# A change to a kernel

A Trainium2 kernel in raw Bass. Each change is traced through the code before it is run; then its result is given, and at the end why.

## The inputs

From the reference program:

~~~python
D_MODEL = 1024
BATCH = 1
SEQ = 1024
DEPTH = 1
DEC_BATCH = 8
DEC_SEQ = 1
PAST_LEN = 8192
PAGE_SIZE = 128
D_MIX = D_MODEL
ATTN_WIDTH = D_MIX // 2
S5_WIDTH = D_MIX - ATTN_WIDTH
HEAD_DIM = 64
V_DIM = 2 * HEAD_DIM
N_HEADS = ATTN_WIDTH // V_DIM
ROT_DIM = HEAD_DIM // 4
ROPE_THETA = 500000.0
Q_BLOCK = 128
S5_GROUP = 16
S5_GROUPS = S5_WIDTH // S5_GROUP
S5_STATE = 64
N_GROUPS_MOE = 4
EXP_PER_GROUP = 8
N_EXPERTS = N_GROUPS_MOE * EXP_PER_GROUP
TOP_K_IN_GROUP = 2
D_EXPERT = D_MODEL // 4
PROJ_COLS = 2 * N_HEADS * HEAD_DIM * 2 + N_HEADS * V_DIM + S5_WIDTH
EPS = 1e-5
NEG_INF = -1e30
kernel_name = "hymba_diffattn_s5_hmoe_step"
~~~

The reference program's inputs, by name, type and shape:

~~~text
x_prompt: float32 [1, 1024, 1024]
x_sample: float32 [8, 1, 1024]
cache_k: float32 [1, 640, 128, 8, 64]
cache_v: float32 [1, 640, 128, 4, 128]
state_s5_re: float32 [1, 8, 32, 64]
state_s5_im: float32 [1, 8, 32, 64]
page_table: int32 [8, 64]
ln1_g: float32 [1, 1024]
w_in: float32 [1, 1024, 2048]
lambda_q1: float32 [1, 64]
lambda_k1: float32 [1, 64]
lambda_q2: float32 [1, 64]
lambda_k2: float32 [1, 64]
subln_g: float32 [1, 128]
s5_a_re: float32 [1, 32, 64]
s5_a_im: float32 [1, 32, 64]
s5_log_dt: float32 [1, 32]
s5_b_re: float32 [1, 32, 64, 16]
s5_b_im: float32 [1, 32, 64, 16]
s5_c_re: float32 [1, 32, 16, 64]
s5_c_im: float32 [1, 32, 16, 64]
s5_d: float32 [1, 512]
w_glu: float32 [1, 512, 512]
b_glu: float32 [1, 512]
w_out: float32 [1, 1024, 1024]
ln2_g: float32 [1, 1024]
w_router_group: float32 [1, 1024, 4]
b_router_group: float32 [1, 4]
w_router_expert: float32 [1, 4, 1024, 8]
b_router_expert: float32 [1, 4, 8]
w_gate: float32 [1, 32, 1024, 256]
w_up: float32 [1, 32, 1024, 256]
w_down: float32 [1, 32, 256, 1024]
ln_f_g: float32 [1024]
~~~

## The kernel

This version passes the check below. Parts that the changes do not touch are left out, as marked.

~~~python
import numpy as np
import concourse.bass as bass
from concourse import mybir
from contextlib import ExitStack
SEQ, NB, D = 1024, 8, 1024
TT = SEQ + NB
KD = D // 128
NT = SEQ // 128
H, HD, VD = 4, 64, 128
QKW = 2 * H * HD
PROJ = 4 * QKW
NPAGE, PG = 64, 128
# ... lines 13 to 19 left out
NROT = 8
# ... lines 21 to 27 left out
NE, EG, NG = 32, 8, 4
DE = D // 4
CAP = 128 - NB
MAXT = 52
# ... lines 32 to 40 left out
C_I8, C_I32, C_THR, C_TOK, C_VAL, C_TI = 688, 696, 728, 737, 746, 755
C_NH = C_TI + 128
C_END = C_NH + 1
# ... lines 44 to 68 left out
def streams():
# ... lines 70 to 109 left out
    S, C, T, O = [], [], [], []
# ... lines 111 to 145 left out
    fin += [(("pick1",), 0.0, [(("r", NT - 1), 0.5)]), (("pick2",), 0.0, [(("pick1",), 5.0)]),
            (("rank",), 3.1, [(("pick2",), 5.0)]), (("rt0",), 0.0, [(("rank",), 0.5)]), (("rt1",), 0.0, [(("rt0",), 9.0)]),
# ... lines 148 to 155 left out
def make_plan():
# ... lines 157 to 170 left out
    while True:
        heads = []
        for rank, k in enumerate(lists):
            if at[k] < len(lists[k]):
                unit, cost, after = lists[k][at[k]]
                if all(x in end for x, _ in after):
# ... lines 177 to 180 left out
                    heads.append((ready, rank, k))
# ... lines 182 to 184 left out
        ready, rank, k = min(soon, key=lambda x: x[1]) if soon else min(heads)
# ... lines 186 to 218 left out
def hymba_step(nc, io):
    f32, i32, u32 = mybir.dt.float32, mybir.dt.int32, mybir.dt.uint32
    ALU, ACT, AX = mybir.AluOpType, mybir.ActivationFunctionType, mybir.AxisListType.X
    MUL, ADD, SUB, MAX, MIN = ALU.mult, ALU.add, ALU.subtract, ALU.max, ALU.min
# ... lines 223 to 232 left out
    with ctx:
        def sb(name, shape, dt=f32):
            return ctx.enter_context(nc.sbuf_tensor(name, shape, dt))
        def sem(name):
            return ctx.enter_context(nc.semaphore(name))
        consts = sb("consts", [128, C_END])
        ident, ones = consts[:, C_ID:C_ID + 128], consts[:, C_ONE:C_ONE + 128]
        causal = consts[:, C_MASK:C_MASK + 128]
# ... lines 241 to 259 left out
        st = sb("st", [128, 32])
        arena = sb("arena", [128, 29304])
# ... lines 262 to 267 left out
        kT = region(0, H * SEQ, "p (h n) -> p h n", h=H)
        sq = region(0, 2 * TT, "p (s n) -> p s n", s=2)
        sumrow = region(2 * TT, TT)[0:1]
        diag = region(D, SEQ, "p (i n) -> p i n", i=NT)
# ... lines 272 to 280 left out
        rep = region(21632, SEQ)
        du = region(22656, QKW)[0:NB]
        ustage = [region(b, SEQ, "p (s c) -> p s c", s=CH) for b in (23808, 24896)]
# ... lines 284 to 314 left out
        x1 = region(0, (NT + 1) * D, "p (t n) -> p t n", t=NT + 1)
# ... lines 316 to 322 left out
        ids = sb("ids", [128, MAXT], u32)
        dst = sb("dst", [128, MAXT], u32)
        idc = sb("idc", [128, 8], u32)
        rows = sb("rows", [NB, 2], u32)
        wts = sb("wts", [128, 2, NT + 1])
        plan_t = sb("plan_t", [1, MAXT + 2], i32)
        R = [region(b, SEQ, "p (t n) -> p t n", t=NT) for b in (21504, 22528)]
        TO = [region(b, NT * MAXT, "p (t n) -> p t n", t=NT) for b in (23552, 23968)]
# ... lines 331 to 333 left out
        WX = [region(21504, 6144), ringf[:, 0:6144], region(9216, 6144), xmf[:, 0:6144]]
        Wgu = [w[:, 0:4096].rearrange("p (k n) -> p k n", k=KD) for w in WX]
        Wdn = [w[:, 4096:6144].rearrange("p (k n) -> p k n", k=2) for w in WX]
        hg = [qpad[:, :, :, :].rearrange("p h b n -> p (h b n)"), ringf[:, 6144:7168]]
        hgT = [x.rearrange("p (k n) -> p k n", k=KD) for x in (region(28280, 1024), xmf[:, 6144:7168])]
# ... lines 339 to 346 stand in the diff
        WA = ctx.enter_context(nc.psum_tensor("WA", [128, 512 * BANKS], f32))
        W = [WA[:, 1024 * i:1024 * i + 1024] for i in range(3)]
        ps_full = [sem(f"ps_full{i}") for i in range(BANKS)]
        ps_free = [sem(f"ps_free{i}") for i in range(BANKS)]
        s_cst, s_lamv, s_lam = sem("s_cst"), sem("s_lamv"), sem("s_lam")
        s_wk = [sem(f"s_wk{k}") for k in range(KD)]
        s_xk = [sem(f"s_xk{k}") for k in range(KD)]
        s_pg = [sem(f"s_pg{k}") for k in range(RING // QP)]
        s_pgfree = sem("s_pgfree")
        s_tab = sem("s_tab")
        s_sq, s_sqread, s_xg, s_rstd, s_rep = sem("s_sq"), sem("s_sqread"), sem("s_xg"), sem("s_rstd"), sem("s_rep")
        s_dq, s_drope, s_dst, s_qbd = sem("s_dq"), sem("s_drope"), sem("s_dst"), sem("s_qbd")
        s_u = sem("s_u")
        s_k, s_q, s_v, s_kr, s_qr, s_kT, s_qT = (sem(x) for x in (
            "s_k", "s_q", "s_v", "s_kr", "s_qr", "s_kT", "s_qT"))
        s_kst = [sem(f"s_kst{n}") for n in range(2)]
        s_vst = sem("s_vst")
        s_mx, s_exp, s_comb, s_ATs, s_att = sem("s_mx"), sem("s_exp"), sem("s_comb"), sem("s_ATs"), sem("s_att")
        s_ms, s_rs = sem("s_ms"), sem("s_rs")
        s_mix = sem("s_mix")
        s_score, s_evac, s_nk, s_m1, s_mT, s_mrep, s_mb, s_nb, s_pexp = (sem(x) for x in (
            "s_score", "s_evac", "s_nk", "s_m1", "s_mT", "s_mrep", "s_mb", "s_nb", "s_pexp"))
        s_l, s_lP, s_ptw, s_pv, s_o4, s_aP, s_ad, s_ad2, s_dmix = (sem(x) for x in (
            "s_l", "s_lP", "s_ptw", "s_pv", "s_o4", "s_aP", "s_ad", "s_ad2", "s_dmix"))
        s_ust = [sem(f"s_ust{n}") for n in range(2)]
        s_dve5, s_act5, s_ld5, s_uz, s_u5, s_Td, s_h0, s_dk = (sem(x) for x in (
            "s_dve5", "s_act5", "s_ld5", "s_uz", "s_u5", "s_Td", "s_h0", "s_dk"))
        s_pA, s_pB, s_pt5, s_ks, s_Xs, s_scan, s_sqy, s_gx, s_g5, s_y5, s_yst = (sem(x) for x in (
            "s_pA", "s_pB", "s_pt5", "s_ks", "s_Xs", "s_scan", "s_sqy", "s_gx", "s_g5", "s_y5", "s_yst"))
        s_zt, s_mix2, s_wl, s_wo, s_x1 = (sem(x) for x in ("s_zt", "s_mix2", "s_wl", "s_wo", "s_x1"))
        s_xo, s_sq2, s_h2, s_h2T = (sem(x) for x in (
            "s_xo", "s_sq2", "s_h2", "s_h2T"))
        s_hst = [sem(f"s_hst{n}") for n in range(2)]
        s_fx = sem("s_fx")
        s_rexp, s_rex2, s_oh, s_lst, s_route = (sem(x) for x in ("s_rexp", "s_rex2", "s_oh", "s_lst", "s_route"))
        m_w = [sem(f"m_w{n}") for n in range(4)]
        m_hg = [sem(f"m_hg{n}") for n in range(2)]
        m_st = [sem(f"m_st{n}") for n in range(2)]
        m_sd = [sem(f"m_sd{n}") for n in range(2)]
        m_T, m_hT, m_gu, m_th, m_he, m_heT, m_heS, m_y, m_ys = (sem(x) for x in (
# ... lines 387 to 393 stand in the diff
            p, n = SPOT[key][0:2]
            return WA[:, 512 * p:512 * p + 512 * n]
        def filled(*key):
            return ps_full[SPOT[key][0]], SPOT[key][2]
        def full_sem(*key):
            return ps_full[SPOT[key][0]]
        def free_sem(*key):
            return ps_free[SPOT[key][0]]
# ... lines 402 to 410 left out
        def _(sp):
            sp.dma_start(ptab[:, :], io["page_table"]).then_inc(s_tab, 16)
            for k in range(KD):
                sp.dma_start(xm[:, k, :], io["xT"][k, :, :]).then_inc(s_xk[k], 16)
                for n, w in enumerate((w_q, w_k, w_v, w_u)):
                    sp.dma_start(w[:, k, :], io["w_in"][n, k, :, :]).then_inc(s_wk[k], 16)
            sp.wait_ge(s_tab, 16)
            page_regs = [ctx.enter_context(sp.register(f"page{j}")) for j in range(GRP)]
            def eight(cache, first, unit, half):
                sp.load(page_regs, ptab[0:1, bass.ds(first, GRP)])
                pages = [sp.snap(x, min_val=0, max_val=POOL - 1) for x in page_regs]
                for n, j in enumerate((0, 2, 4, 6, 1, 3, 5, 7)):
                    if n % QP == 0:
                        sp.wait_ge(s_pgfree, unit * PARTS + (n // QP + 1))
                    sp.dma_start(ring[:, GRP * half + j, :], cache[bass.ds(pages[j], 1), :, :]
                                 .rearrange("a p n -> p (a n)")).then_inc(s_pg[PARTS * half + n // QP], 16)
            with sp.Fori(0, NPASS) as x:
                with sp.Fori(0, TURNS) as t:
# ... lines 429 to 432 left out
                with sp.Fori(0, SPP) as y:
                    with sp.Fori(0, TURNS) as t:
# ... lines 435 to 437 left out
            def weights(e, v):
                sp.dma_start(Wgu[v], io["w_gu"][e, :, :, :].rearrange("a p k n -> p (a k) n")).then_inc(m_w[v], 16)
                sp.dma_start(Wdn[v], io["w_dn"][e, :, :, :].rearrange("a p k n -> p (a k) n")).then_inc(m_w[v], 16)
            sp.wait_ge(s_route, 1)
            weights(slice(0, 1), 0)
            sp.wait_ge(s_pgfree, RING // QP + NB * 2 * NPAGE // QP)
            weights(slice(1, 2), 1)
            sp.wait_ge(*filled("o", NT))
            weights(slice(2, 3), 2)
            weights(slice(3, 4), 3)
            n4 = sp.value_load(plan_t[0:1, MAXT:MAXT + 1], min_val=NE // 4, max_val=MAXT // 4)
            with sp.Fori(1, n4) as q:
                for v in range(4):
# ... lines 451 to 462 stand in the diff
                    sp.dma_start(io["y_s"], x1[0:NB, NT, :]).then_inc(f_st, 16)
            sp.wait_ge(f_st, 16 * (NT + 1))
        @block.gpsimd
        def _(gp):
            gp.dma_start(consts[:, :], io["consts"]).then_inc(s_cst, 16)
# ... lines 468 to 479 left out
            def root(x, key):
                gp.wait_ge(s_ms, POW[key] + 1)
                gp.tensor_tensor(x, x, consts[0:x.shape[0], C_NH:C_NH + 1].to_broadcast(list(x.shape)), ALU.pow).then_inc(s_rs, 1)
            def O(i, h):
                if h == H - 1:
                    root(st[:, 24:28], ("O", i, h))
            def dout():
                root(st[0:32, 30:31], ("dout",))
# ... lines 488 to 550 left out
            def ld1():
                gp.wait_ge(s_yst, 16 * (CH + 1) * NQ)
                for n in range(NQ):
                    gp.dma_start(yT[:, n, 0:SEQ], io["y5_scratch"][n, :, :, :].rearrange("p s c -> p (s c)"))\
                        .then_inc(s_wl, 16)
                    gp.dma_start(yT[:, n, SEQ:TT], io["ys_scratch"][n, :, :]).then_inc(s_wl, 16)
# ... lines 557 to 560 left out
            def ld3():
# ... lines 562 to 566 left out
                for i in range(NT):
                    gp.dma_start(x1[:, i, :], io["x_p"][i, :, :]).then_inc(s_x1, 16)
                gp.dma_start(x1[0:NB, NT, :], io["x_s"]).then_inc(s_x1, 16)
            def hn(i):
                root(st[:, 28 + i % 2:29 + i % 2], ("hn", i))
# ... lines 572 to 575 left out
            def gather(q, v):
                gp.indirect_dma_start(hg[v % 2][0:CAP, :], None, io["h2_scratch"],
                                      bass.IndirectOffsetOnAxis(ap=idc[0:CAP, v:v + 1], axis=0))\
                    .then_inc(m_hg[v % 2], 16)
            def scatter(q, v):
                gp.wait_ge(m_ys, 4 * q + (v + 1))
                gp.dma_start(io["y_dec"][bass.ds(4 * NB * q + NB * v, NB), :], yb[v % 2][CAP:128, :]).then_inc(m_sd[v % 2], 16)
                gp.indirect_dma_start(io["y_scratch"], bass.IndirectOffsetOnAxis(ap=idc[0:CAP, 4 + v:5 + v], axis=0),
                                      yb[v % 2][0:CAP, :], None).then_inc(m_st[v % 2], 16)
# ... lines 585 to 601 left out
                gather(0, v)
            n3 = gp.value_load(plan_t[0:1, MAXT + 1:MAXT + 2], min_val=NE // 4 - 1, max_val=MAXT // 4 - 1)
            with gp.Fori(0, n3) as q:
                for v in range(4):
                    scatter(q, v)
                    gather(q + 1, v)
# ... lines 608 to 623 stand in the diff
                gp.wait_ge(s_ust[n], 32)
                gp.wait_ge(s_hst[n], 16 * (NT // 2))
                gp.wait_ge(s_kst[n], 16 * (NT // 2))
            gp.wait_ge(s_vst, 16 * NT)
        @block.scalar
        def _(act):
            def stats():
                for k in range(KD):
                    act.wait_ge(s_xk[k], 16)
                    if k >= 2:
                        act.wait_ge(s_sqread, k - 1)
                    act.activation(sq[:, k % 2, :], xm[:, k, :], ACT.Square).then_inc(s_sq, 1)
            def dqkv():
                act.wait_ge(*filled("dp"))
                for n, out in enumerate((qk[0:NB, 0:QKW], qk[0:NB, QKW:2 * QKW], dv[:, :], du)):
                    act.activation(out, slot("dp")[32 * n:32 * n + NB, 0:QKW], ACT.Copy)
                act.drain().then_inc(free_sem("dp"), 1)
                act.drain().then_inc(s_dq, 1)
            def dprep():
                act.wait_ge(*filled("rep"))
                act.activation(rep, slot("rep")[:, :], ACT.Copy).then_inc(s_rep, 1)
                act.drain().then_inc(free_sem("rep"), 1)
            def k(i, f):
# ... lines 647 to 657 left out
                act.drain().then_inc(free_sem("k", i), 1)
            def kt(i):
# ... lines 660 to 664 left out
                act.drain().then_inc(free_sem("kT", i), 1)
            def v(i, f):
# ... lines 667 to 671 left out
                act.drain().then_inc(free_sem("v", i), 1)
            def q(i, f):
# ... lines 674 to 682 left out
                act.drain().then_inc(free_sem("q", i), 1)
            def qt(i):
# ... lines 685 to 688 left out
                act.drain().then_inc(free_sem("qT", i), 1)
            def S(i, h):
# ... lines 691 to 695 left out
                for c in range(2):
                    act.wait_ge(s_mx, 2 * n + c + 1)
                    act.activation(P[:, n % 2, c, 0:w], slot("S", i, h, c)[:, 0:w], ACT.Exp,
                                   bias=st[:, 4 * (n % 2) + c:4 * (n % 2) + c + 1], scale=HD ** -0.5,
                                   accum_out=st[:, 4 * (n % 2) + 2 + c:4 * (n % 2) + 3 + c])
                    act.drain().then_inc(free_sem("S", i, h, c), 1)
                    act.drain().then_inc(s_exp, 1)
            def T(i, h):
# ... lines 704 to 706 left out
                act.drain().then_inc(free_sem("AT", i, h), 1)
            def ot(i):
# ... lines 709 to 712 left out
                act.drain().then_inc(free_sem("oT", i), 1)
# ... lines 714 to 722 left out
            def m3(x):
                act.wait_ge(s_nb, x + 1)
                act.activation(sall[:, :, :], sall[:, :, :], ACT.Exp, bias=mrow[:, 1:2], scale=HD ** -0.5,
                               accum_out=mrow[:, 2:3])
                act.activation(snew[:, :], snew[:, :], ACT.Exp, bias=mrow[:, 1:2], scale=HD ** -0.5,
                               accum_out=mrow[:, 3:4])
                act.drain().then_inc(s_pexp, 1)
            def pt(x):
                for n in range(4):
                    act.wait_ge(*filled("PT", x, n))
                    act.activation(sall[:, n, :], slot("PT", x, n)[:, :], ACT.Copy)
                    act.drain().then_inc(free_sem("PT", x, n), 1)
                act.wait_ge(*filled("PTn", x))
                act.activation(ptn[:, :], slot("PTn", x)[0:NB, 0:128], ACT.Copy)
                act.drain().then_inc(free_sem("PTn", x), 1)
                act.drain().then_inc(s_ptw, 1)
            def s5a():
# ... lines 740 to 744 left out
                act.activation(r8, sm5[:, 1, :], ACT.Exp, scale=float(CH)).then_inc(s_act5, 1)
            def bP(n):
                act.wait_ge(*filled("pt", n))
                act.activation(PT5.rearrange("p m j q -> p (m j q)"), slot("pt", n)[:, :], ACT.Copy).then_inc(s_pt5, 1)
                act.drain().then_inc(free_sem("pt", n), 1)
            def bK(n):
# ... lines 751 to 756 left out
                act.drain().then_inc(free_sem("kk", n), 1)
            def bX(n, j):
# ... lines 759 to 761 left out
                act.drain().then_inc(free_sem("X", n, j), 1)
            def bY(n, y):
                act.wait_ge(*filled("Y", n, y))
                act.activation(ytile(y), ypsum(n, y), ACT.Square, scale=float(np.sqrt(0.044715))).then_inc(s_sqy, 1)
# ... lines 766 to 768 left out
            def glu(n, a):
# ... lines 770 to 780 left out
                act.drain().then_inc(free_sem("z", n, a), 1)
                act.drain().then_inc(s_zt, 1)
            def hn(i):
# ... lines 784 to 788 left out
                act.activation(h2[0:r, i % 2, :], x1[0:r, i, :], ACT.Square,
                               accum_out=st[0:r, 28 + i % 2:29 + i % 2]).then_inc(s_sq2, 1)
# ... lines 791 to 811 left out
            def store(q, v, first=False):
                act.wait_ge(m_y, 4 * q + (v + 1))
                if not (first and v < 2):
                    act.wait_ge(m_st[v % 2], 32 * q + 16 * (v // 2))
                    act.wait_ge(m_sd[v % 2], 32 * q + 16 * (v // 2))
                act.activation(yb[v % 2], W[1][:, :], ACT.Copy).then_inc(m_ys, 1)
            def step(q, v, first=False, last=False):
# ... lines 819 to 824 stand in the diff
            n3 = act.value_load(plan_t[0:1, MAXT + 1:MAXT + 2], min_val=NE // 4 - 1, max_val=MAXT // 4 - 1)
            tanh(0, 0)
            for v in range(4):
                step(0, v, first=True)
                if v == 2:
                    pick_last()
            with act.Fori(1, n3) as q:
                for v in range(4):
                    step(q, v)
            for v in range(4):
                step(n3, v, last=True)
            for n in range(2):
# ... lines 837 to 846 stand in the diff
                dve.drain().then_inc(s_ms, 1)
                dve.wait_ge(s_rs, POW[key] + 1)
            def mean_sq(out, in_, n):
                dve.tensor_scalar(out, in_, 1.0 / n, EPS, MUL, ADD)
            def root_wait(key):
                dve.wait_ge(s_rs, POW[key] + 1)
            def rotate(x, rows, tile):
                a = x.shape[-1] // HD
                v = x.rearrange("p (g d) -> p g d", d=HD)
                x1, x2 = v[:, :, 0:NROT], v[:, :, NROT:2 * NROT]
# ... lines 857 to 859 left out
                dve.tensor_tensor(t[0], x1, cos, MUL)
                dve.tensor_tensor(t[1], x2, sin, MUL)
                dve.tensor_tensor(t[2], x2, cos, MUL)
                dve.tensor_tensor(t[3], x1, sin, MUL)
                dve.drain()
                dve.tensor_tensor(x1, t[0], t[1], SUB)
                dve.tensor_tensor(x2, t[2], t[3], ADD)
                dve.drain()
            def lam():
# ... lines 869 to 876 left out
                dve.tensor_tensor(lamt[:, 4:5], lamt[:, 3:4], lamt[:, 2:3], SUB)
# ... lines 878 to 880 left out
            def stats():
# ... lines 882 to 887 left out
                dve.tensor_copy(sumrow[:, 0:SEQ], slot("ss")[0:1, :])
                dve.tensor_copy(sumrow[:, SEQ:TT], SC[0:1, 0:NB])
                dve.drain().then_inc(s_row, 1)
                dve.drain().then_inc(free_sem("ss"), 1)
                dve.memset(rstd[:, NT:NT + 1], 1.0)
                dve.scalar_tensor_tensor(wmap[:, 0:SPP, :].rearrange("p y h -> p (y h)"), consts[:, C_M1:C_M1 + SPP * H],
                                         lamt[:, 7:8], consts[:, C_M0:C_M0 + SPP * H], MUL, ADD)
# ... lines 895 to 901 left out
                dve.memset(st[:, :], 1.0)
# ... lines 903 to 916 left out
            def dprep():
# ... lines 918 to 927 left out
                dve.drain().then_inc(free_sem("dqt"), 1)
                dve.drain().then_inc(s_qbd, 1)
            def u(n, a, f):
# ... lines 931 to 940 left out
                dve.drain().then_inc(free_sem("u", n, a), 1)
# ... lines 942 to 951 left out
            def S(i, h):
                n, w = H * i + h, 128 * (i + 1)
                for c in range(2):
# ... lines 955 to 958 left out
                    dve.reduce_max(st[:, 8 + c:9 + c], S[:, 0:w], AX)
                    dve.drain()
                    dve.tensor_scalar(st[:, 4 * (n % 2) + c:4 * (n % 2) + c + 1], st[:, 8 + c:9 + c],
                                      -HD ** -0.5, None, MUL)
                    dve.drain().then_inc(s_mx, 1)
            def C(i, h):
                n, w = H * i + h, 128 * (i + 1)
                dve.wait_ge(s_exp, 2 * n + 2)
                l0, l1 = (st[:, 4 * (n % 2) + 2 + c:4 * (n % 2) + 3 + c] for c in range(2))
                r0, r1, cf = (st[:, 16 + 4 * (n % 2) + c:17 + 4 * (n % 2) + c] for c in range(3))
# ... lines 969 to 976 left out
            def O(i, h):
# ... lines 978 to 982 left out
                dve.tensor_scalar(o, slot("O", i, h)[:, 0:VD], st[:, 16 + 4 * (n % 2):17 + 4 * (n % 2)], None, MUL)
                dve.drain().then_inc(free_sem("O", i, h), 1)
                dve.tensor_tensor(rtf[:, 0:128], o, o, MUL)
                dve.drain()
                dve.reduce_sum(st[:, 24 + h:25 + h], rtf[:, 0:128], AX)
                dve.drain()
                if h == H - 1:
                    mean_sq(st[:, 24:28], st[:, 24:28], VD)
                    dve.drain().then_inc(s_ms, 1)
            def AN(i):
                root_wait(("O", i, H - 1))
                a = att.rearrange("p (h d) -> p h d", h=H)
                dve.tensor_tensor(a, a, st[:, 24:28].unsqueeze(2).to_broadcast([128, H, VD]), MUL)
                dve.drain().then_inc(s_att, 1)
            def m1(x):
# ... lines 998 to 1002 left out
                dve.tensor_tensor(snew[0:32, :], nkP, consts[0:32, C_NEG + NB * x:C_NEG + NB * x + NB], ADD)
# ... lines 1004 to 1038 left out
            def dout():
# ... lines 1040 to 1042 left out
                mean_sq(st[0:32, 30:31], slot("dss")[0:32, 0:1], VD)
                dve.drain().then_inc(s_ms, 1)
                dve.drain().then_inc(free_sem("dss"), 1)
            def dout2():
                root_wait(("dout",))
                dve.tensor_scalar(dg32, consts[0:32, C_ID:C_ID + 32], st[0:32, 30:31], None, MUL)
# ... lines 1049 to 1051 left out
                dve.drain().then_inc(free_sem("drep"), 1)
                dve.drain()
                dve.tensor_scalar(xm[:, 0:H, SEQ:TT], aD2[:, :, :], colw[:, 2 * KD:2 * KD + 1], None, MUL)
                dve.drain().then_inc(s_dmix, 1)
            def cmul(out, a, b, t, neg_im=False):
# ... lines 1057 to 1061 left out
                dve.tensor_tensor(out[0], out[0], t[0], SUB)
                if neg_im:
                    dve.scalar_tensor_tensor(out[1], out[1], -1.0, t[1], MUL, SUB)
# ... lines 1065 to 1182 left out
            def bH(n):
# ... lines 1184 to 1194 left out
                dve.tensor_tensor(X[0], B, X[0], SUB)
# ... lines 1196 to 1207 left out
                dve.tensor_tensor(X[0], X[0], A, SUB)
# ... lines 1209 to 1224 left out
            def bG(n, y):
                dve.wait_ge(s_g5, 2 * n + y + 1)
                dve.scalar_tensor_tensor(ytile(y), ytile(y), 1.0, ypsum(n, y), ADD, MUL).then_inc(s_y5, 1)
                dve.drain().then_inc(free_sem("Y", n, y), 1)
            def glu(n, a):
# ... lines 1230 to 1232 left out
                if n < 4:
                    out = xm[:, 4 + n, 0:SEQ].rearrange("p (c s) -> p s c", s=CH)[:, 4 * a:4 * a + 4, :]
                    y = yT[:, n, 512 * a:512 * a + 512].rearrange("p (s c) -> p s c", s=4)
                    t3 = t.rearrange("p (s c) -> p s c", s=4)
                else:
                    t = t[:, 0:4 * NB]
                    out, y, t3 = xm[:, 4:8, SEQ:TT], yT[:, :, SEQ:TT], t.rearrange("p (k b) -> p k b", k=4)
# ... lines 1240 to 1243 left out
            def out_(i, a=1, f=1):
# ... lines 1245 to 1247 left out
                if i < NT:
                    dve.wait_ge(*filled("o", i, a))
                    q = x1[:, i, 512 * a:512 * a + 512]
                    dve.tensor_tensor(q, q, slot("o", i, a)[:, :], ADD)
                    dve.drain().then_inc(free_sem("o", i, a), 1)
                else:
                    dve.wait_ge(*filled("o", i))
                    for c in range(4):
                        q = x1[0:NB, NT, 256 * c:256 * c + 256]
                        dve.tensor_tensor(q, q, slot("o", i)[32 * c:32 * c + NB, 0:256], ADD)
                    dve.drain().then_inc(free_sem("o", i), 1)
                if a == 1:
                    dve.drain().then_inc(s_xo, 1)
            def hn(i):
                dve.wait_ge(s_sq2, i + 1)
                mean_sq(st[:, 28 + i % 2:29 + i % 2], st[:, 28 + i % 2:29 + i % 2], D)
                dve.drain().then_inc(s_ms, 1)
            def hs(i):
                r = 128 if i < NT else NB
                root_wait(("hn", i))
                dve.tensor_scalar(h2[0:r, i % 2, :], x1[0:r, i, :], st[0:r, 28 + i % 2:29 + i % 2], None, MUL)
                dve.drain().then_inc(s_h2, 1)
            def hT(i):
                r = 128 if i < NT else NB
                dve.wait_ge(*filled("hT", i))
                if i == NT:
                    last = [x[:, :, CAP:128] for x in hgT]
                    dve.tensor_tensor(last[0], slot("hT", i)[:, :].rearrange("p (k n) -> p k n", k=KD)[:, :, 0:r],
                                      colw[:, KD:2 * KD].unsqueeze(2).to_broadcast([128, KD, r]), MUL)
                    dve.drain().then_inc(free_sem("hT", i), 1)
# ... lines 1278 to 1284 left out
                dve.drain().then_inc(free_sem("hT", i), 1)
                dve.drain().then_inc(s_h2T, 1)
            def r_(i):
# ... lines 1288 to 1290 left out
                dve.drain().then_inc(free_sem("r", i), 1)
# ... lines 1292 to 1297 left out
            T9, EQ = NT + 1, ALU.is_equal
            ex = rtf[:, 0:5 * T9].rearrange("p (t n) -> p t n", t=T9)
            over, incl, B, zero = (rtf[:, 64 + 32 * a:96 + 32 * a] for a in range(4))
            big, cmp_, iota = region(25184, 288), region(25472, (MAXT - NE) * NE), region(26112, MAXT)
            big8, OH8 = region(28056, 32), [region(28088 + 32 * c, 32) for c in range(2)]
            f9, gtop, gsum, t1, t2 = (small(T9) for _ in range(5))
            v4, ghot = small(T9, NG), small(T9, NG)
            el, v8, hot1, hot2 = (small(T9, EG) for _ in range(4))
            def wide(x, n, t=T9):
                return x.unsqueeze(2).to_broadcast([128, t, n])
            def row(c, n, t=T9):
                return consts[:, c:c + n].unsqueeze(1).to_broadcast([128, t, n])
            def first_max(x, n, top, v, hot, low):
# ... lines 1311 to 1313 left out
                dve.tensor_tensor(v, x, wide(top, n, m), EQ)
                dve.drain()
                dve.scalar_tensor_tensor(v, v, -8.0, row(C_I8, n, m), MUL, ADD)
# ... lines 1317 to 1319 left out
                dve.tensor_tensor(hot, v, wide(low, n, m), EQ)
                dve.drain()
            def pick_a(lo, hi):
# ... lines 1323 to 1325 left out
                first_max(gl, NG, gtop[:, t], v4[:, t, :], ghot[:, t, :], f9[:, t])
                dve.tensor_tensor(ex[:, t, 0:NG], gl, wide(gtop[:, t], NG, m), SUB)
                b4 = (big[:, 0:256] if lo == 0 else big8).rearrange("p (t g e) -> p t g e", t=m, g=NG)
                dve.tensor_tensor(b4, els, ghot[:, t, :].unsqueeze(3).to_broadcast([128, m, NG, EG]), MUL)
# ... lines 1330 to 1332 left out
                first_max(el[:, t, :], EG, t1[:, t], v8[:, t, :], hot1[:, t, :], f9[:, t])
            def pick_b(lo, hi):
# ... lines 1335 to 1338 left out
                dve.tensor_tensor(ex[:, t, NG], t2[:, t], t1[:, t], SUB)
                dve.drain().then_inc(s_rexp, 1)
                gh4 = ghot[:, t, :].unsqueeze(3).to_broadcast([128, m, NG, EG])
                for c, hot in enumerate((hot1, hot2)):
# ... lines 1343 to 1345 left out
            def pick_w(lo, hi):
# ... lines 1347 to 1349 left out
                dve.tensor_scalar(t1[:, t], ex[:, t, NG], 1.0, None, ADD)
                dve.drain()
                dve.tensor_tensor(gsum[:, t], gsum[:, t], t1[:, t], MUL)
                dve.drain()
                dve.reciprocal(wts[:, 0, t], gsum[:, t])
                dve.drain()
                dve.tensor_tensor(wts[:, 1, t], wts[:, 0, t], ex[:, t, NG], MUL)
# ... lines 1357 to 1359 left out
            def pick2():
# ... lines 1361 to 1367 left out
                dve.tensor_tensor(iota, row(C_TI, MAXT, 1)[:, 0, :], consts[:, C_TOK:C_TOK + 1].to_broadcast([128, MAXT]), ADD)
                dve.drain()
                dve.scalar_tensor_tensor(iota, row(C_TI, MAXT, 1)[:, 0, :], 127.0, iota, MUL, ADD)
                dve.drain()
                dve.tensor_scalar(iota, iota, float(2 * SEQ + 1), None, ADD)
            def pick_rows():
                for c in range(2):
                    dve.tensor_tensor(big8, OH8[c], consts[:, C_I32:C_I32 + NE], MUL)
                    dve.drain()
                    dve.reduce_sum(f9[:, NT:T9], big8, AX)
                    dve.drain()
                    dve.scalar_tensor_tensor(rows[:, c:c + 1], f9[0:NB, NT:T9], float(NB), consts[0:NB, C_TOK:C_TOK + 1], MUL, ADD)
                    dve.drain()
                dve.drain().then_inc(s_lst, 1)
# ... lines 1382 to 1388 stand in the diff
                    dve.drain()
                    dve.reduce_sum(out, big3, AX)
                    dve.drain()
                dve.tensor_tensor(c8t, wide(r8t, EG, NT), thr.to_broadcast([128, NT, EG]), ALU.is_ge)
# ... lines 1393 to 1411 stand in the diff
                total = slot("rank")[:, 256:288]
                c8 = big[:, 0:256].rearrange("p (e m) -> p e m", m=EG)
                dve.tensor_tensor(c8, total.unsqueeze(2).to_broadcast([128, NE, EG]), thr.to_broadcast([128, NE, EG]),
                                  ALU.is_gt)
                dve.drain()
                dve.reduce_sum(over, c8, AX)
                dve.drain()
                dve.tensor_tensor_scan(incl, zero, over, 0.0, ADD, ADD)
                dve.drain()
                dve.scalar_tensor_tensor(B, incl, float(NE - 1), over, ADD, SUB)
# ... lines 1422 to 1433 stand in the diff
                cm = cmp_.rearrange("p (k e) -> p k e", k=X)[0:1]
                te = rtf[0:1, 256:256 + MAXT + 2]
                n5 = X // 4
                dve.tensor_tensor(cm, incl[0:1, :].unsqueeze(1).to_broadcast([1, X, NE]), k16, ALU.is_le)
                dve.tensor_copy(te[:, 0:NE], consts[0:1, C_I32:C_I32 + NE])
                dve.tensor_scalar(zero[0:1, 0:n5], consts[0:1, C_I8:C_I8 + n5], 4.0, None, MUL)
                dve.drain()
                dve.reduce_sum(te[:, NE:MAXT], cm, AX)
                dve.tensor_tensor(zero[0:1, 8:8 + n5], incl[0:1, NE - 1:NE].to_broadcast([1, n5]), zero[0:1, 0:n5], ALU.is_gt)
                dve.drain()
                dve.tensor_scalar(te[:, NE:MAXT], te[:, NE:MAXT], float(NE - 1), None, MIN)
                dve.reduce_sum(te[:, MAXT:MAXT + 1], zero[0:1, 8:8 + n5], AX)
                dve.drain()
                dve.tensor_scalar(te[:, MAXT + 1:], te[:, MAXT:MAXT + 1], float(NE // 4 - 1), None, ADD)
                dve.tensor_scalar(te[:, MAXT:MAXT + 1], te[:, MAXT:MAXT + 1], float(NE // 4), None, ADD)
# ... lines 1449 to 1451 left out
                got, e52, d52 = slot("ids")[:, 0:MAXT], big[:, 0:MAXT], big[:, 64:64 + MAXT]
                dve.scalar_tensor_tensor(e52, got, 0.0, iota, EQ, MUL)
# ... lines 1454 to 1456 left out
                dve.tensor_scalar(e52, d52, float(SEQ), -float(SEQ), ALU.is_ge, MUL)
                dve.tensor_copy(dst[:, :], d52)
                dve.drain()
                dve.tensor_tensor(e52, e52, d52, ADD)
                dve.drain()
                dve.tensor_scalar(ids[:, :], e52, float(SEQ - 1), None, MIN)
# ... lines 1463 to 1468 stand in the diff
                                  .rearrange("p (k n) -> p k n", k=KD)[:, :, 0:CAP],
                                  colw[:, KD:2 * KD].unsqueeze(2).to_broadcast([128, KD, CAP]), MUL).then_inc(m_hT, 1)
            def turn0():
                scale(0, 0, slot("t0"))
                dve.drain().then_inc(free_sem("t0"), 1)
# ... lines 1474 to 1491 left out
            n3 = dve.value_load(plan_t[0:1, MAXT + 1:MAXT + 2], min_val=NE // 4 - 1, max_val=MAXT // 4 - 1)
# ... lines 1493 to 1504 left out
            with dve.Fori(1, n3) as q:
                for v in range(4):
                    silu(q, v)
                    scale(q, v + 2)
            for v in range(4):
# ... lines 1510 to 1539 stand in the diff
        @block.tensor
        def _(pe):
            def mm(out, lhsT, rhs, first=True, last=True, **kw):
                return pe.matmul(out, lhsT, rhs, start=first, stop=last, **kw)
            def stats():
                pe.nop().then_inc(s_pgfree, RING // QP)
                pe.wait_ge(s_cst, 96)
                for k in range(KD):
                    pe.wait_ge(s_sq, k + 1)
                    for out, c0, c1 in ((slot("ss")[:, 0:512], 0, 512), (slot("ss")[:, 512:SEQ], 512, SEQ),
                                        (SC[:, 0:NB], SEQ, TT)):
# ... lines 1551 to 1553 left out
                pe.nop().then_inc(full_sem("ss"), 1)
                pe.wait_ge(s_row, 1)
                for t in range(NT + 1):
                    cols = sumrow[:, 128 * t:128 * t + 128] if t < NT else sumrow[:, SEQ:TT]
# ... lines 1558 to 1560 left out
            def dqkv():
                pe.wait_ge(s_xg, KD)
                vacant(pe, "dp")
                for k in range(KD):
                    pe.wait_ge(s_wk[k], 64)
                    for n, w in enumerate((w_q, w_k, w_v, w_u)):
                        last = mm(slot("dp")[32 * n:32 * n + NB, 0:512], xm[:, k, SEQ:TT], w[:, k, :], k == 0, k == KD - 1)
# ... lines 1568 to 1623 left out
                    last.then_inc(full_sem("S", i, h, c), 1)
# ... lines 1625 to 1647 left out
            def landed(x, unit, half, p):
                pe.wait_ge(s_pg[PARTS * half + p], 16 * QP * (SPP * UPB * x + unit // 2 + 1))
            def K(x, t, g, y, p):
# ... lines 1651 to 1655 left out
                landed(x, 2 * SPP * t + SPP * g + y, y % 2, p)
# ... lines 1657 to 1668 left out
                pe.nop().then_inc(s_pgfree, 1)
# ... lines 1670 to 1681 left out
            def pt(x):
                pe.wait_ge(s_pexp, x + 1)
                for n in range(4):
# ... lines 1685 to 1689 left out
                    if n == 0:
                        pe.wait_ge(s_l, 2 * x + 1)
                        mm(lP, consts[:, C_SUM:C_SUM + 128], mrow[:, 2:3]).then_inc(s_lP, 1)
                vacant(pe, "PTn", x)
                pe.transpose(slot("PTn", x)[0:NB, 0:128], snew[:, :], ident).then_inc(full_sem("PTn", x), 1)
            def Vv(x, y, r, g, p):
# ... lines 1696 to 1703 left out
                landed(x, SPP * UPB + UPB * y + 2 * r + g, g, p)
# ... lines 1705 to 1735 left out
            def bK(n):
                pe.wait_ge(s_pB, n + 1)
                vacant(pe, "kk", n)
                for j in range(JQ):
                    for e in range(2):
                        p = slice(64 * e, 64 * e + 64)
                        c = 512 * e + 128 * j
                        for m, C in enumerate((CLr, CLn)):
# ... lines 1744 to 1824 left out
            def rank_():
                pe.wait_ge(s_oh, 1)
                vacant(pe, "rank")
                rank = slot("rank")[:, 0:288]
# ... lines 1829 to 1834 left out
                last.then_inc(full_sem("rank"), 1)
# ... lines 1836 to 1851 left out
            def turn0():
# ... lines 1853 to 1855 left out
                pe.nop().then_inc(full_sem("t0"), 1)
# ... lines 1857 to 1899 left out
            n3 = pe.value_load(plan_t[0:1, MAXT + 1:MAXT + 2], min_val=NE // 4 - 1, max_val=MAXT // 4 - 1)
# ... lines 1901 to 1943 left out
def layout(x):
# ... lines 1945 to 1952 left out
    consts, rope = constants()
# ... lines 1954 to 1988 left out
    io = {k[3:]: nc.dram_tensor(k, v.shape, mybir.dt.from_np(v.dtype), kind="ExternalInput").ap()
          for k, v in arrays.items()}
    for k, shape in OUTS.items():
        io[k] = nc.dram_tensor(f"out_{k}", shape, mybir.dt.float32, kind="ExternalOutput").ap()
    for k, shape in SCRATCH.items():
        io[k] = nc.dram_tensor(k, shape, mybir.dt.float32, kind="Internal").ap()
# ... lines 1995 to 2004 left out
~~~

## The check

Each version is built for the chip and then run in the instruction-level simulator with its race detector on. The run must end, and the outputs must be finite and agree with the reference within bounds. A version can fail by a data race, a semaphore race, a deadlock, NaN or inf, wrong values, a read of memory that it has not written, or a refusal by the build. The simulator fills memory that was never written with NaN and refuses most reads of bytes that still belong to an earlier tile.

## Change 1, to the kernel above

~~~diff
--- before.py
+++ after.py
@@ -339,8 +339,9 @@
         yb = [region(15360 + 1024 * s, 1024) for s in range(2)]
         tg, he, heT_ = ([region(17408 + 512 * a + 256 * s, 256) for s in range(2)] for a in range(3))
         lnf = region(19456, D)
-        yg = [[w[:, 2048 * s + 1024 * c:2048 * s + 1024 * c + 1024] for c in range(2)]
-              for w in (WX[2], WX[0], WX[3]) for s in range(3)]
+        yrow = [[w[:, 1024 * s:1024 * s + 1024] for w in ws for s in range(6)] for ws in ((WX[0], WX[1]), (WX[2], WX[3]))]
+        yg = [[yrow[c][i] for c in range(2)] for i in range(NT)] + [yrow[1][NT:NT + 2]]
+        FIN = [NT] + list(range(NT))
         SC = ctx.enter_context(nc.psum_tensor("SC", [128, 512], f32))
         OD = ctx.enter_context(nc.psum_tensor("OD", [128, 512], f32))
         nkP, mxT, mbP, lP = OD[0:32, 0:NB], OD[0:1, 128:256], OD[:, 256:257], OD[:, 257:258]
@@ -387,7 +388,7 @@
             "m_T", "m_hT", "m_gu", "m_th", "m_he", "m_heT", "m_heS", "m_y", "m_ys"))
         s_stored = sem("s_stored")
         s_row, s_col = sem("s_row"), sem("s_col")
-        f_g = s_xk + [sem("f_gd")]
+        f_g, f_g0 = s_xk + [sem("f_gd")], s_wk
         f_gf, f_x, f_sq, f_ms, f_rs, f_out, f_st = (sem(x) for x in (
             "f_gf", "f_x", "f_sq", "f_ms", "f_rs", "f_out", "f_st"))
         def slot(*key):
@@ -451,12 +452,12 @@
                     e = sp.value_load(plan_t[0:1, bass.ds(4 * q + v, 1)], min_val=0, max_val=NE - 1)
                     sp.wait_ge(m_y, 4 * q + (v - 3))
                     weights(bass.ds(e, 1), v)
-            sp.wait_ge(s_stored, 1)
-            for i in range(NT):
-                for c in range(2):
-                    sp.dma_start(yg[i][c], io["y_scratch"][SEQ * c + 128 * i:SEQ * c + 128 * i + 128, :]).then_inc(f_g[i], 16)
-            for i in range(NT + 1):
-                sp.wait_ge(f_out, i + 1)
+            for c, landed in enumerate((f_g0, f_g)):
+                sp.wait_ge(s_stored, c + 1)
+                for i in range(NT):
+                    sp.dma_start(yg[i][c], io["y_scratch"][SEQ * c + 128 * i:SEQ * c + 128 * i + 128, :]).then_inc(landed[i], 16)
+            for n, i in enumerate(FIN):
+                sp.wait_ge(f_out, n + 1)
                 if i < NT:
                     sp.dma_start(io["y_p"][i, :, :], x1[:, i, :]).then_inc(f_st, 16)
                 else:
@@ -608,16 +609,16 @@
             for v in range(4):
                 scatter(n3, v)
             gp.wait_ge(s_lst, 3)
-            gp.wait_ge(s_stored, 1)
+            gp.wait_ge(s_stored, 2)
             for c in range(2):
                 gp.indirect_dma_start(yg[NT][c][0:NB, :], None, io["y_dec"][0:NE * NB, :],
                                       bass.IndirectOffsetOnAxis(ap=rows[0:NB, c:c + 1], axis=0)).then_inc(f_g[NT], 16)
-            def inv_rms(i):
-                gp.wait_ge(f_ms, i + 1)
+            def inv_rms(n, i):
+                gp.wait_ge(f_ms, n + 1)
                 x = st[:, i:i + 1]
                 gp.tensor_tensor(x, x, consts[:, C_NH:C_NH + 1], ALU.pow).then_inc(f_rs, 1)
-            for i in range(NT + 1):
-                inv_rms(i)
+            for n, i in enumerate(FIN):
+                inv_rms(n, i)
             gp.wait_ge(s_dst, 48)
             gp.wait_ge(s_fx, 32 * NQ)
             for n in range(2):
@@ -819,6 +820,10 @@
                 turned(q, v)
                 if not (last and v == 3):
                     tanh(q, v + 1)
+                else:
+                    act.wait_ge(m_st[1], 32 * n3 + 16)
+                    act.wait_ge(m_st[0], 32 * n4)
+                    act.nop().then_inc(s_stored, 1)
                 store(q, v, first)
             act.wait_ge(s_route, 1)
             n4 = act.value_load(plan_t[0:1, MAXT:MAXT + 1], min_val=NE // 4, max_val=MAXT // 4)
@@ -837,10 +842,10 @@
                 act.wait_ge(m_st[n], 32 * n4)
                 act.wait_ge(m_sd[n], 32 * n4)
             act.nop().then_inc(s_stored, 1)
-            for i in range(NT + 1):
-                act.wait_ge(f_x, i + 1)
+            for n, i in enumerate(FIN):
+                act.wait_ge(f_x, n + 1)
                 r = 128 if i < NT else NB
-                act.activation(yb[i % 2][0:r, :], x1[0:r, i, :], ACT.Square, accum_out=st[0:r, i:i + 1]).then_inc(f_sq, 1)
+                act.activation(yb[n % 2][0:r, :], x1[0:r, i, :], ACT.Square, accum_out=st[0:r, i:i + 1]).then_inc(f_sq, 1)
         @block.vector
         def _(dve):
             def root(key):
@@ -1382,7 +1387,8 @@
             r8t, q8t, e8t, b8t, g8t = (x[:, 0:NT] for x in (f9, gtop, gsum, t1, t2))
             c8t, big3 = v8[:, 0:NT, :], big[:, 0:256].rearrange("p (t e) -> p t e", t=NT)
             thr = consts[:, C_THR + 1:C_THR + 9].unsqueeze(1)
-            def ranked(c, last_r):
+            tile_, row_, swap = [ghot[:, 0:NT, c] for c in range(2)], [ghot[:, 0:NT, 2 + c] for c in range(2)], v4[:, 0:NT, 0]
+            def ranked(c):
                 rank = slot("rank")[:, 0:256].rearrange("p (t e) -> p t e", t=NT)
                 for src, out in ((rank, r8t), (row(C_I32, NE, NT), e8t), (B.unsqueeze(1).to_broadcast([128, NT, NE]), b8t)):
                     dve.tensor_tensor(big3, OH[c], src, MUL)
@@ -1393,19 +1399,30 @@
                 dve.drain()
                 dve.reduce_sum(q8t, c8t, AX)
                 dve.drain()
-                dve.scalar_tensor_tensor(r8t, q8t, -float(CAP), r8t, MUL, ADD)
+                dve.scalar_tensor_tensor(row_[c], q8t, -float(CAP), r8t, MUL, ADD)
                 dve.tensor_scalar(g8t, q8t, 0.0, None, ALU.is_gt)
                 dve.tensor_tensor(e8t, e8t, q8t, ADD)
                 dve.drain()
                 dve.tensor_tensor(g8t, g8t, b8t, MUL)
                 dve.drain()
-                dve.tensor_tensor(e8t, e8t, g8t, ADD)
-                dve.drain()
-                dve.tensor_tensor(TO[c], row(C_TI, MAXT, NT), wide(e8t, MAXT, NT), EQ)
-                dve.tensor_scalar(g8t, consts[:, C_TOK:C_TOK + NT], float(SEQ * c + 1), None, ADD)
+                dve.tensor_tensor(tile_[c], e8t, g8t, ADD)
+                dve.drain()
+            def listed(c):
+                dve.tensor_tensor(TO[c], row(C_TI, MAXT, NT), wide(tile_[c], MAXT, NT), EQ)
+                dve.scalar_tensor_tensor(g8t, swap, float(SEQ - 2 * SEQ * c), consts[:, C_TOK:C_TOK + NT], MUL, ADD)
+                dve.drain()
+                dve.tensor_scalar(g8t, g8t, float(SEQ * c + 1), None, ADD)
                 dve.drain()
                 dve.tensor_tensor(TO[c], TO[c], wide(g8t, MAXT, NT), MUL)
-                dve.tensor_tensor(R[c], row(C_TI, 128, NT), wide(r8t, 128, NT), EQ)
+                dve.tensor_tensor(R[c], row(C_TI, 128, NT), wide(row_[c], 128, NT), EQ)
+                dve.drain()
+            def swapped():
+                dve.tensor_tensor(t1[:, 0:NT], wts[:, 1, 0:NT], wts[:, 0, 0:NT], SUB)
+                dve.drain()
+                dve.tensor_tensor(t1[:, 0:NT], t1[:, 0:NT], swap, MUL)
+                dve.drain()
+                dve.tensor_tensor(wts[:, 0, 0:NT], wts[:, 0, 0:NT], t1[:, 0:NT], ADD)
+                dve.tensor_tensor(wts[:, 1, 0:NT], wts[:, 1, 0:NT], t1[:, 0:NT], SUB)
                 dve.drain()
             def rt0():
                 dve.wait_ge(*filled("rank"))
@@ -1422,12 +1439,15 @@
                 dve.drain()
                 dve.tensor_tensor(B, B, consts[:, C_I32:C_I32 + NE], SUB)
                 dve.drain()
-                ranked(0, None)
+                ranked(0)
+                ranked(1)
+                dve.tensor_tensor(swap, tile_[0], tile_[1], ALU.is_gt)
+                dve.drain().then_inc(free_sem("rank"), 1)
+                listed(0)
                 dve.drain().then_inc(s_lst, 1)
             def rt1():
-                ranked(1, None)
+                listed(1)
                 dve.drain().then_inc(s_lst, 1)
-                dve.drain().then_inc(free_sem("rank"), 1)
             def lists():
                 X = MAXT - NE
                 k16 = consts[0:1, C_TI:C_TI + X].unsqueeze(2).to_broadcast([1, X, NE])
@@ -1463,6 +1483,7 @@
                 dve.drain().then_inc(free_sem("ids"), 1)
                 dve.tensor_copy(idc[:, 0:4], ids[:, 0:4])
                 dve.drain().then_inc(s_route, 1)
+                swapped()
             def scale(q, v, src=None):
                 dve.wait_ge(m_T, 4 * q + (v + 1))
                 dve.tensor_tensor(hgT[v % 2][:, :, 0:CAP], (W[0] if src is None else src)[:, :]
@@ -1510,30 +1531,37 @@
                 silu(n3, v, more=False)
                 if v < 2:
                     scale(n3, v + 2)
+            def weighted(i, c):
+                r = 128 if i < NT else NB
+                dve.scalar_tensor_tensor(x1[0:r, i, :], yg[i][c][0:r, :], wts[0:r, c, i:i + 1], x1[0:r, i, :], MUL, ADD)
+                dve.drain()
             def combine(i):
-                r = 128 if i < NT else NB
-                dve.wait_ge(f_g[i], 32 + (16 if i < NT else 0))
-                for c in range(2):
-                    dve.scalar_tensor_tensor(x1[0:r, i, :], yg[i][c][0:r, :], wts[0:r, c, i:i + 1],
-                                             x1[0:r, i, :], MUL, ADD)
-                    dve.drain()
+                dve.wait_ge(f_g[i], 32)
+                if i == NT:
+                    weighted(i, 0)
+                weighted(i, 1)
                 dve.drain().then_inc(f_x, 1)
-            def mean(i):
-                dve.wait_ge(f_sq, i + 1)
+            def mean(n):
+                i = FIN[n]
+                dve.wait_ge(f_sq, n + 1)
                 mean_sq(st[:, i:i + 1], st[:, i:i + 1], D)
                 dve.drain().then_inc(f_ms, 1)
-            def normed(i):
+            def normed(n):
+                i = FIN[n]
                 r = 128 if i < NT else NB
-                dve.wait_ge(f_rs, i + 1)
+                dve.wait_ge(f_rs, n + 1)
                 dve.scalar_tensor_tensor(x1[0:r, i, :], x1[0:r, i, :], st[0:r, i:i + 1], lnf[0:r, :], MUL, MUL)\
                     .then_inc(f_out, 1)
+            for i in range(NT):
+                dve.wait_ge(f_g0[i], 80)
+                weighted(i, 0)
             dve.wait_ge(f_gf, 16)
-            for i in range(NT + 1):
+            for n, i in enumerate(FIN):
                 combine(i)
-                if i >= 1:
-                    mean(i - 1)
-                if i >= 2:
-                    normed(i - 2)
+                if n >= 1:
+                    mean(n - 1)
+                if n >= 2:
+                    normed(n - 2)
             mean(NT)
             normed(NT - 1)
             normed(NT)
~~~

### Trace

1. The diff, in order.
- Buffers: `yg` is rebuilt from `yrow`; for tiles 0 to 7 slot c=0 lies in `WX[0]`, `WX[1]`, slot c=1 in `WX[2]`, `WX[3]`. `FIN` is [8,0,...,7].
- `f_g0 = s_wk`, a reused semaphore list.
- SP: the y loads are split into two rounds on `s_stored` 1 and 2; stores follow `FIN`.
- gpsimd: the decode gather waits for `s_stored` 2; `inv_rms` follows `FIN`.
- scalar: an early `s_stored` increment in `step(n3, 3, last=True)`; the Square loop follows `FIN`.
- vector: `ranked` is split into `ranked`/`listed`, with `tile_`, `row_`, `swap`; `free_sem("rank")` moves; `swapped()` follows `s_route`; `combine` is split.

2. Addresses. `WX[0]` is arena floats 21504 to 27648 and `WX[2]` is 9216 to 15360; `x1` ends at 9216 and `yb` starts at 15360. Each `yrow[c]` has 12 pieces of 1024. For c=0, i=0..5 fill `WX[0]` and i=6,7 use `ringf[0:2048]`. For c=1, i=0..5 fill `WX[2]` and i=6,7 use `xmf[0:2048]`. `yg[8]` is `yrow[1][8:10]`, `xmf[2048:4096]`. No two overlap, and `hg`, `hgT` start at 6144 of ring and xm.

3. Are `WX[0]` and `WX[1]` free at `s_stored` 1? The new wait is `act.wait_ge(m_st[0], 32 * n4)`. The plan gives n4 = n3+1 (`NE // 4` against `NE // 4 - 1`). Each group adds 32 to `m_st[0]`, from v=0 and v=2, so the value needs the last group's v=2 scatter. That scatter follows `m_ys` 4·n3+3, which follows `m_y` 4·n3+3, after PE's products for v=0,1,2. The weights in `WX[0]`, `WX[1]` are spent; v=3 reads `WX[3]`.

4. Can those waits hang? Store(n3,2) ran in the previous `step`. gpsimd's tail issues scatters 0, 1, 2 before waiting for `m_ys` 4·n3+4, so both counts come without store(n3,3). `m_st[1]` at 32·n3+16 is v=1; v=3 cannot help fill it, since its store comes after. The names `n3`, `n4` are bound in the enclosing function before the first `step` call, and the branch is reached only with `last`.

5. Do rows 0..1023 of `y_scratch` have all their data while the v=3 scatter of the last tile is still to come? That depends on the swap. `B` becomes exclusive overflow + 31 − e, so an overflow entry gets tile e+q+31+excl−e = 32+excl+(q−1), and a first one gets e. These are the processing positions 4q+v.
`swap` is 1 where `tile_[0] > tile_[1]`. `listed(0)` gives tok+1+1024·swap; `listed(1)` gives tok+1025−1024·swap. So the smaller tile of each token goes to the lower half. The two experts of a token differ, hence the tiles differ, and the last tile can hold only upper-half entries. Example: tiles 40 and 3, swap=1, values tok+1025 and tok+1. Correct.

6. Padding: an empty place takes `iota`, at least 2049, so its destination is at or beyond row 2048. The last scatter touches no row under 1024. Would a race check count the indirect write as the whole tensor? Printed scatters v=0 and v=1 use different semaphores with no wait for the first one's completion between them, and the Trainium skill's DMA page says DMAs on one queue are not ordered by the queue. A whole-tensor rule without queue order would object to that pair as well. How the detector resolves indices is not printed; this stays the main doubt.

7. Lifetime of the new temporaries. `ghot` columns 0..3 over `0:NT` hold tiles and rows; `v4[:, 0:NT, 0]` holds swap. `ghot` is last needed for the one-hots in `pick_b`, before rank. The decode pick uses index NT only, by its `t` slices. `ranked` writes `v8`, `f9`, `gtop`, `gsum`, `t1`, `t2`, `big`, none of them these.

8. `swapped()` runs after `s_route`, and SP then loads `WX[0]`, up to 27648. Could `small` lie there? Its definition is left out. Its printed demand is 5·9+2·36+4·72 = 405 floats, and 27648+405 = 28053, just under `big8` at 28056. That fits a place past `WX[0]`, and `iota` ending at 26164 does not rule out another. The line is unseen, but the sizes favour safety.

9. Is `wts` for 0..NT complete before `swapped`? The call of `pick_w(0, NT)` is left out. Units `pick1` and `pick2` precede `rank`, and on scalar only `pick_last` is placed in the expert loop, which points to an early call for the prefill. Then `t1 = (w1−w0)·swap`, w0+t1, w1−t1 exchange the weights, drained between dependent lines. Column NT is untouched, which suits the decode rows, whose lists are not swapped.

10. `free_sem("rank")` now rises in `rt0` after `ranked(1)`. `listed` reads `tile_`, `row_`, `swap` and consts, not the bank; `total` was read earlier. `s_lst` still rises once per unit, with `R[c]` and `TO[c]` drained. `R[0]` formerly was written before `ranked(1)` read `OH[1]`; now later, so nothing is exposed.
The moved PSUM reads in `ranked(1)` sit ahead of that drained increment. Strided `tile_`, `row_`, `swap` are ordinary free-dimension SBUF operands.

11. Semaphore counts. `s_wk[k]` receives four weight loads, 64, and PE waits for 64; one more load gives 80, the new wait. `s_xk[i]` has 16 plus one load, 32. `f_gd` has two gathers, 32. The old 48 was 16+32, so the arithmetic agrees. The new increments come long after PE passed its 64, through the whole chain of phases. Other uses of `s_wk` in omitted lines cannot be seen.

12. Final loop. Trip n=0: `combine(8)` adds both decode parts, `f_x` 1. Trip n=1: `combine(0)`, `mean(0)` on column 8 after `f_sq` 1. Trip n=2: `combine(1)`, `mean(1)`, `normed(0)`. Trip n=8: `combine(7)`, `mean(7)`, `normed(6)`; the tail does `mean(8)`, `normed(7)`, `normed(8)`. gpsimd, scalar and SP walk the same `FIN` with counts n+1, so each increment meets its own tile. `yb[n % 2]` is free after the `m_st`, `m_sd` waits.

13. The early `weighted(i, 0)` loop stands after `silu(n3, 3)`, the last vector work that v=3 needs, so vector cannot block the last tile. `x1` is then read by nobody else until `f_x`. `weighted` drains between the two adds. In round two, `WX[2]` and `WX[3]` are loaded after `s_stored` 2, which follows all scatters and so PE's last read.

14. Weighing: no fault was found in the printed lines. The riskiest new access is SP's read of the lower half of `y_scratch` beside the last scatter; `tensor_tensor(swap, tile_[0], tile_[1], ALU.is_gt)` closes it by keeping that half out of the last tile. Remaining doubts are a race detector with whole-tensor indirect writes and the unseen place of `small`. The forecast is a pass.

Verdict before the run: it passes the check (chance of passing: 77 in 100).

### Result

The version passed the check.

## Why change 1 passed

A near version failed with a data race:

~~~text
RaceCondition: Single-core race (core 0)
WRITE(arena) without proper synchronization with prior op WRITE(arena) which is Activation instruction #376, but this WRITE is only synchronized with Activation instructions through #375.
Prior Instruction I-2610 : ACT Activation wait:S[f_x]>=1 out=[dt.float32@arena_set+15360:[[29304, 8], [1, 1024]], dt.float32@st_set+8:[[32, 8], [1, 1]]] in=[dt.float32@arena_set+8192:[[29304, 8], [1, 1024]], 0, 1, 0] func=ActivationFunctionType.Square  update:S[f_sq]++1
[cut]
~~~

From that version to this one:

~~~diff
--- before.py
+++ after.py
@@ -846,5 +846,5 @@
                 act.wait_ge(f_x, n + 1)
                 r = 128 if i < NT else NB
-                act.activation(yb[i % 2][0:r, :], x1[0:r, i, :], ACT.Square, accum_out=st[0:r, i:i + 1]).then_inc(f_sq, 1)
+                act.activation(yb[n % 2][0:r, :], x1[0:r, i, :], ACT.Square, accum_out=st[0:r, i:i + 1]).then_inc(f_sq, 1)
         @block.vector
         def _(dve):
~~~

The fragile place is the scalar engine's final loop. Each Square writes a throwaway full-width result into one of two `yb` slots, and nothing in that loop waits for the previous Square.

Protection comes from vector. In trip n+2, `combine` raises `f_x` to n+3 after trip n+1 ran `mean(n)`, which waited for `f_sq` n+1. So Square n+2 is ordered after Square n, but Square n+1 is not: for trip 1, vector raises `f_x` to 2 before any `mean`. A slot may therefore be reused only two trips later, which `yb[n % 2]` guarantees.

With `yb[i % 2]`, `FIN` begins 8, 0, both even, so trips 0 and 1 both write `yb[0]`. The near message fits: its prior instruction, #376, waits `S[f_x]>=1`, writes arena 15360 (`yb[0]`) and reads 8192 (`x1` tile 8). The later write is cut from the message; it is likely tile 0's Square, synchronized only "through #375". That two unsynchronized writes of the scalar engine to one slot count as a race is the message's rule. The old order 0 to 8 alternated slots, so `i % 2` was safe there.

The early `s_stored` and the swapped lists also passed in this simulated run; the chip was not run.

The trace in hindsight. No single step decided it; the pass rested on steps 3 to 5 and 11 to 13, whose counts recompute correctly, yet the place where the near version broke was not closed. Step 12's "`yb[n % 2]` is free after the `m_st`, `m_sd` waits" holds only for the first use of each slot; trips 2 to 8 rewrite a slot and rely on `f_sq` through `mean`. Step 14 therefore ranks another access as riskiest.

Step 7's list of what `ranked` writes is incomplete: "none of them these" holds for the arrays it names, but `ranked` also writes `row_[c]` and `tile_[c]`, columns of `ghot`, by design. Step 2: "`hg`, `hgT` start at 6144 of ring and xm" holds only for index 1; `hg[0]` is `qpad`, `hgT[0]` arena 28280.

Steps 8 and 9 guessed at left-out lines. The pass settles step 6's detector doubt and shows no fault from `small` in this run.

To carry over. When a loop's visiting order changes, recheck every buffer parity taken from the tile index: find how many trips back the semaphores really order a write, and alternate by trip number if consecutive tiles can share a slot.
